# Transformer trunk layer: convolution, chunk mixing, feed-forward, gated embedding, final normalisation

A Trainium2 kernel in Tile, and a series of changes to it. Each change is traced through the code, then its result is given.

`plan()` lists groups of 128-by-128 weight blocks, and the kernel streams them through `raw` tiles, splits each into F32R high and low parts, and multiplies them on TensorE into three `acc` slots of PSUM. The 31-tap convolutions, their normalisation and the chunk mixing are queued as closures in `todo` and `urgent`; `deal()` traces some of them after every four weights, as a credit rate allows. VectorE runs the taps into `cv` tiles, ScalarE the activations, and results pass through shared tags such as `hd0`–`hd11`, `res`, `t` and the two-slot `misc` of PSUM. Semaphores follow from tile dependencies. A tile waits for its tag's slot to be released, and `keep_in_program_order` holds an instruction behind the one traced before it on its engine, which for a sample half-tap is its own prompt half.

## The inputs

The reference program's inputs, by name, type and shape:

~~~text
x_prompt: float32 [1, 512, 2048]
x_sample: float32 [8, 8, 2048]
p_prompt: float32 [1, 1, 512, 256]
p_sample: float32 [1, 8, 8, 256]
state_conv_a: float32 [1, 8, 30, 1024]
state_ffn_conv: float32 [1, 8, 2, 11264]
g_mix: float32 [1, 2048]
w_in: float32 [1, 2048, 4096]
w_dw_a: float32 [1, 31, 1024]
b_dw_a: float32 [1, 1024]
g_ln_a: float32 [1, 1024]
b_ln_a: float32 [1, 1024]
g_ln_v: float32 [1, 1024]
b_ln_v: float32 [1, 1024]
w_s: float32 [1, 8, 128, 128]
b_s: float32 [1, 8, 128]
w_out: float32 [1, 2048, 2048]
g_ffn: float32 [1, 2048]
w_up: float32 [1, 2048, 11264]
w_dw_f: float32 [1, 3, 11264]
b_dw_f: float32 [1, 11264]
w_down: float32 [1, 5632, 2048]
g_ple: float32 [1, 2048]
w_ple_gate: float32 [1, 2048, 2048]
w_ple_proj: float32 [1, 256, 2048]
g_final: float32 [2048]
~~~

## The kernel

This version passes the check below.

~~~python
from collections import deque
from contextlib import ExitStack
import concourse.bass as bass
import concourse.tile as tile
from concourse import mybir
from concourse._compat import with_exitstack
F32 = mybir.dt.float32
F32R = mybir.dt.float32r
AF = mybir.ActivationFunctionType
ALU = mybir.AluOpType
PSUM = bass.MemoryType.PSUM
P = 128
D = 2048
KT = D // P
SEQ = 512
DB, DS = 8, 8
HT = 288
TOK = 2 * HT
NA = 8
NB = 8
TAPS = 31
HIST = TAPS - 1
DFF = 5632
NF = DFF // P
DPLE = 256
EPS = 1e-6
EXT = DB * (2 + DS) + 2 + SEQ
RATE1, RATE2 = 1.4, 1.9
LAST = [14, 15]
LATE = [4, 5, 6, 7]
CHUNKS = [6, 6, 6, 6, 5, 5, 5, 5]
VEC = {}
_n = 0
for _name, _w in (("g_mix", KT), ("w_dw_a", NA * TAPS), ("b_dw_a", NA), ("g_ln_a", NA), ("b_ln_a", NA),
                  ("g_ffn", KT), ("w_dw_f", 2 * NF * 3), ("b_dw_f", 2 * NF), ("g_ple", KT), ("g_final", KT)):
    VEC[_name] = _n
    _n += _w
NVEC = _n
UNIT = 8
SUB = 4
def plan():
    groups = []
    def add(phase, w, outs, ks):
        groups.append((phase, [(w, m) for m in outs], list(ks)))
    ks = range(KT)
    def gate(i):
        return NA + i
    def val(i):
        return i
    def vee(j):
        return 3 * NA + j
    def you(j):
        return 2 * NA + j
    add("mix", "w_in", [gate(0), val(0), gate(1)], ks)
    add("mix", "w_in", [val(1)], ks)
    for i in range(2, NA):
        add("mix", "w_in", [vee(i - 2)], ks)
        add("mix", "w_in", [you(i - 2)], ks)
        add("mix", "w_in", [gate(i)], ks)
        add("mix", "w_in", [val(i)], ks)
    add("mix", "w_in", [vee(NB - 2)], ks)
    add("mix", "w_in", [you(NB - 2)], ks)
    add("mix", "w_in", [vee(NB - 1), you(NB - 1)], ks)
    early = [k for k in range(KT) if k not in LATE]
    add("out", "w_out", [0, 1, 2], early)
    for m in range(3, KT):
        add("out", "w_out", [m], early)
    add("out2", "w_out", [0, 1, 2], LATE)
    for m in range(3, KT):
        add("out2", "w_out", [m], LATE)
    j0 = 0
    for c, n in enumerate(CHUNKS):
        js = list(range(j0, j0 + n))
        j0 += n
        ups = [x for j in js for x in (j, NF + j)]
        if c == 0:
            add("up", "w_up", ups[:3], [k for k in early if k < KT - 1] + LATE + [KT - 1])
            ups = ups[3:]
        for m in ups:
            add("up", "w_up", [m], ks)
        add("down", "w_down", [0, 1, 2], js)
        for m in range(3, KT):
            add("down", "w_down", [m], js)
    add("ple", "w_ple_gate", [0, 1, 2], ks)
    for m in range(3):
        add("ple", "w_ple_proj", [m], range(DPLE // P))
    for m in range(3, KT):
        add("ple", "w_ple_proj", [m], range(DPLE // P))
        if m not in LAST:
            add("ple", "w_ple_gate", [m], ks)
    for m in LAST:
        add("tail", "w_ple_gate", [m], ks)
    return groups
def weight_order():
    return [(w, k, m) for _, outs, ks in plan() for k in ks for w, m in outs]
@with_exitstack
def trunk_kernel(ctx: ExitStack, tc: tile.TileContext, A, O):
    nc = tc.nc
    groups = plan()
    order = weight_order()
    n_w = len(order)
    assert n_w % UNIT == 0
    pool = ctx.enter_context(tc.tile_pool(name="sb", bufs=1))
    psum = ctx.enter_context(tc.tile_pool(name="ps", bufs=1, space=PSUM))
    def tl(shape, tag, name, bufs=1, dt=F32):
        return pool.tile(shape, dt, tag=tag, name=name, bufs=bufs)
    def tmp(name, shape=(P, 2, HT)):
        return tl(list(shape), "t", name, bufs=6)
    raws, parts = {}, {}
    def load_unit(u):
        if u in raws or u * UNIT >= n_w:
            return
        t = tl([P, UNIT * P], "raw", f"raw{u}", bufs=3)
        if u == 0:
            nc.sync.dma_start(t[:, : SUB * P], A["wstream"][u][:, : SUB * P])
            nc.sync.dma_start(t[:, SUB * P :], A["wstream"][u][:, SUB * P :])
        else:
            nc.sync.dma_start(t, A["wstream"][u])
        raws[u] = t
    def split_sub(s):
        if s in parts or s * SUB >= n_w:
            return
        u = s * SUB // UNIT
        load_unit(u)
        load_unit(u + 1)
        load_unit(u + 2)
        o = (s * SUB % UNIT) * P
        raw = raws[u][:, o : o + SUB * P]
        spare = s - (n_w // SUB - 4)
        if spare < 0:
            h = tl([P, SUB * P], "wh", f"wh{s}", bufs=4, dt=F32R)
            l = tl([P, SUB * P], "wl", f"wl{s}", bufs=4, dt=F32R)
        else:
            h = tl([P, SUB * P], f"hd{4 + 2 * spare}", f"wh{s}", dt=F32R)
            l = tl([P, SUB * P], f"hd{5 + 2 * spare}", f"wl{s}", dt=F32R)
        nc.scalar.activation(h, raw, AF.Copy)
        nc.vector.tensor_tensor(out=l, in0=raw, in1=h.bitcast(F32), op=ALU.subtract)
        parts[s] = (h, l)
    def weights(i):
        s, o = i // SUB, (i % SUB) * P
        for a in range(s, s + (4 if i >= 12 else 2)):
            split_sub(a)
        h, l = parts[s]
        return h[:, o : o + P], l[:, o : o + P]
    vec = tl([P, NVEC - KT], "vec", "vec")
    vec0 = tl([P, KT], "vec0", "vec0")
    nc.scalar.dma_start(vec0, A["vecs"][:, :KT])
    def v(name, i):
        if name == "g_mix":
            return vec0[:, i : i + 1]
        c = VEC[name] + i - KT
        return vec[:, c : c + 1]
    xh, xl = {}, {}
    def split_in(k, src, scale):
        h = tl([P, 2, HT], f"xh{k}", f"xh{k}", dt=F32R)
        l = tl([P, 2, HT], f"xl{k}", f"xl{k}", dt=F32R)
        if scale is None:
            nc.scalar.activation(h, src, AF.Copy)
            nc.vector.tensor_tensor(out=l, in0=src, in1=h.bitcast(F32), op=ALU.subtract)
        else:
            nc.scalar.activation(h, src, AF.Copy, scale=scale)
            nc.vector.scalar_tensor_tensor(out=l, in0=src, scalar=scale, in1=h.bitcast(F32),
                                           op0=ALU.mult, op1=ALU.subtract)
        xh[k], xl[k] = h, l
    ss = {}
    def add_square(src, first):
        if first:
            ss["t"] = tl([P, 2, HT], "ssq", "ssq")
            nc.scalar.activation(ss["t"], src, AF.Square)
        else:
            q = tmp("sq")
            nc.scalar.activation(q, src, AF.Square)
            nc.vector.tensor_tensor(out=ss["t"], in0=ss["t"], in1=q, op=ALU.add)
    def misc(shape, name):
        return psum.tile(shape, F32, tag="misc", name=name, bufs=2)
    def rms():
        r = tl([P, 2, HT], "r", "r")
        for h in range(2):
            ps = misc([P, HT], "rps")
            nc.tensor.matmul(ps, ones_d, ss["t"][:, h, :], start=True, stop=True)
            nc.scalar.activation(r[:, h, :], ps, AF.Sqrt, bias=eps_t)
            nc.vector.reciprocal(r[:, h, :], r[:, h, :])
        return r
    warm = tl([P, 1], "early", "warm", bufs=2)
    nc.vector.memset(warm, 1.0)
    nc.scalar.activation(warm, warm, AF.Square)
    x0 = []
    for k in range(KT):
        x0.append(tl([P, 2, HT], f"res{k}", f"x0_{k}"))
        nc.sync.dma_start(x0[k], A["xT"][k])
        if k < 3:
            load_unit(k)
    nc.sync.dma_start(vec, A["vecs"][:, KT:])
    ones_d = tl([P, P], "ones_d", "ones_d")
    nc.gpsimd.memset(ones_d, 1.0 / D)
    eps_t = tl([P, 1], "eps", "eps_t")
    nc.gpsimd.memset(eps_t, EPS)
    ones_h = tl([P, P], "ones_h", "ones_h")
    nc.gpsimd.memset(ones_h, 1.0 / P)
    cen = tl([P, P], "cen", "cen")
    nc.gpsimd.memset(cen, -1.0 / P)
    nc.gpsimd.affine_select(out=cen, in_=cen, pattern=[[-1, P]], compare_op=ALU.not_equal,
                            fill=1.0 - 1.0 / P, base=0, channel_multiplier=1)
    wsT, rows = [], {}
    def load_mixing():
        for q in range(2):
            t = tl([P, 4, P], f"hd{q}", f"wsT{q}")
            nc.sync.dma_start(t, A["wsT"][:, 4 * q : 4 * q + 4, :])
            nc.gpsimd.affine_select(out=t, in_=t, pattern=[[0, 4], [1, P]], compare_op=ALU.is_ge,
                                    fill=0.0, base=0, channel_multiplier=-1)
            wsT.append(t)
        wsb = tl([DB * DS, NB, DB * DS], "hd2", "wsb")
        nc.gpsimd.memset(wsb, 0.0)
        for b in range(DB):
            nc.sync.dma_start(wsb[b * DS : (b + 1) * DS, :, b * DS : (b + 1) * DS], A["wsT"][0:DS, :, 0:DS])
        nc.gpsimd.affine_select(out=wsb, in_=wsb, pattern=[[0, NB], [1, DB * DS]], compare_op=ALU.is_ge,
                                fill=0.0, base=0, channel_multiplier=-1)
        wsT.append(wsb)
        for n, (name, tag) in enumerate((("b_s", 3), ("g_ln_v", 5), ("b_ln_v", 7))):
            rows[name] = []
            for q in range(2):
                t = tl([P, 4, P], f"hd{tag + q}", f"{name}{q}")
                nc.sync.dma_start(t, A[name][4 * q : 4 * q + 4, :].rearrange("(o h) c -> o h c", o=1)
                                    .to_broadcast([P, 4, P]))
                rows[name].append(t)
    def row(name, h):
        return rows[name][h // 4][:, h % 4, :]
    todo, urgent = deque(), deque()
    state = {"credit": 0.0, "rate": 0.0}
    def deal():
        state["credit"] += state["rate"]
        while (urgent or todo) and state["credit"] > 0:
            cost, f = (urgent or todo).popleft()
            f()
            state["credit"] -= cost
        if not (urgent or todo):
            state["credit"] = min(state["credit"], 0.0)
    def flush():
        while urgent or todo:
            (urgent or todo).popleft()[1]()
    def halves(ap):
        return ap.rearrange("p (a b) -> p a b", a=2)
    def seqs(ap):
        return ap.rearrange("p a (b c) -> p a b c", c=DS)
    res, mix = {}, {}
    held = {}
    r = {}
    def gate_done(i, z):
        g = tmp(f"ag{i}")
        nc.vector.tensor_tensor(out=g, in0=z, in1=r["t"], op=ALU.mult)
        nc.scalar.activation(g, g, AF.Sigmoid)
        nc.vector.tensor_tensor(out=g, in0=g, in1=r["t"], op=ALU.mult)
        held["gate", i] = g
    def val_done(i, acc):
        g = held.pop(("gate", i))
        ep = tl([P, HIST + SEQ], f"hd{9 + i % 3}", f"ep{i}")
        es = tl([P, DB, HIST + DS], "es", f"es{i}", bufs=3)
        nc.gpsimd.memset(ep[:, :HIST], 0.0)
        nc.gpsimd.dma_start(es[:, :, :HIST], A["histA"][i])
        nc.vector.tensor_tensor(out=halves(ep[:, HIST:]), in0=acc[:, :, :256], in1=g[:, :, :256], op=ALU.mult)
        nc.vector.tensor_tensor(out=es[:, :, HIST:].rearrange("p (a b) c -> p a b c", a=2),
                                in0=seqs(acc[:, :, 256:HT]), in1=seqs(g[:, :, 256:HT]), op=ALU.mult)
        nc.gpsimd.dma_start(O["conv_a_prompt"][i], ep[:, SEQ:])
        nc.gpsimd.dma_start(O["conv_a_sample"][i], es[:, :, DS:])
        conv_a(i, ep, es)
    def conv_a(i, ep, es):
        box = {}
        def tap(k):
            w = v("w_dw_a", i * TAPS + k)
            if k == 0:
                box["c"] = tl([P, 2, HT], "cv", f"cv{i}", bufs=2)
                cp, cs = box["c"][:, :, :256], box["c"][:, :, 256:HT]
                b = v("b_dw_a", i)
                nc.vector.tensor_scalar(out=cp, in0=halves(ep[:, :SEQ]), scalar1=w, scalar2=b,
                                        op0=ALU.mult, op1=ALU.add)
                tc.keep_in_program_order(nc.vector.tensor_scalar(
                    out=seqs(cs), in0=es[:, :, :DS].rearrange("p (a b) c -> p a b c", a=2),
                    scalar1=w, scalar2=b, op0=ALU.mult, op1=ALU.add))
                return
            cp, cs = box["c"][:, :, :256], box["c"][:, :, 256:HT]
            nc.vector.scalar_tensor_tensor(out=cp, in0=halves(ep[:, k : k + SEQ]), scalar=w, in1=cp,
                                           op0=ALU.mult, op1=ALU.add)
            tc.keep_in_program_order(nc.vector.scalar_tensor_tensor(
                out=seqs(cs), in0=es[:, :, k : k + DS].rearrange("p (a b) c -> p a b c", a=2),
                scalar=w, in1=seqs(cs), op0=ALU.mult, op1=ALU.add))
        def centre(h):
            ps = misc([P, HT], "cen")
            nc.tensor.matmul(ps, cen, box["c"][:, h, :], start=True, stop=True)
            q = tl([P, HT], "q", "qa", bufs=4)
            nc.scalar.activation(q, ps, AF.Square)
            pv = misc([P, HT], "var")
            nc.tensor.matmul(pv, ones_h, q, start=True, stop=True)
            s = tl([P, HT], "q", "qs", bufs=4)
            nc.scalar.activation(s, pv, AF.Sqrt, bias=eps_t)
            nc.vector.reciprocal(s, s)
            if h == 0:
                box["y"] = tmp(f"ya{i}")
            nc.vector.tensor_tensor(out=box["y"][:, h, :], in0=ps, in1=s, op=ALU.mult)
        def fin():
            m = tl([P, 2, HT], f"hd{LATE.index(i)}" if i in LATE else f"res{i}", f"mix{i}")
            nc.scalar.activation(m, box["y"], AF.Silu, bias=v("b_ln_a", i), scale=v("g_ln_a", i))
            mix[i] = m
        for k in range(TAPS):
            todo.append((0.74, lambda k=k: tap(k)))
        todo.append((2.3, lambda: centre(0)))
        todo.append((2.3, lambda: centre(1)))
        todo.append((0.1, fin))
    def vee_done(j, acc):
        g = tmp(f"gv{j}")
        nc.vector.tensor_tensor(out=g, in0=acc[:, :, :HT], in1=r["t"], op=ALU.mult)
        gv = tmp(f"gw{j}", (P, TOK))
        nc.scalar.activation(halves(gv[:, :SEQ]), g[:, :, :256], AF.Gelu_apprx_tanh)
        nc.scalar.activation(halves(gv[:, SEQ:]), g[:, :, 256:], AF.Gelu_apprx_tanh)
        box = {}
        def norm():
            ps = misc([P, 4, P], "vps")
            pq = misc([DB * DS, P], "vpq")
            for c in range(4):
                nc.tensor.matmul(ps[:, c, :], gv[:, c * P : (c + 1) * P], cen, start=True, stop=True)
            nc.tensor.matmul(pq, gv[:, SEQ:], cen, start=True, stop=True)
            s = tl([P, 8], "vs", f"vs{j}", bufs=2)
            junk = tl([P, HT], "q", "junk", bufs=4)
            for c in range(4):
                nc.scalar.activation(junk[:, :P], ps[:, c, :], AF.Square, accum_out=s[:, c : c + 1])
            nc.scalar.activation(junk[: DB * DS, :P], pq, AF.Square, accum_out=s[: DB * DS, 4:5])
            for a in (s[:, :4], s[: DB * DS, 4:5]):
                nc.scalar.activation(a, a, AF.Sqrt, bias=eps_t[: a.shape[0]], scale=1.0 / P)
                nc.vector.reciprocal(a, a)
            vn = tl([P, 5, P], "vn", f"vn{j}", bufs=2)
            for c in range(4):
                nc.vector.scalar_tensor_tensor(out=vn[:, c, :], in0=ps[:, c, :], scalar=s[:, c : c + 1],
                                               in1=row("g_ln_v", j), op0=ALU.mult, op1=ALU.mult)
            vs = vn[: DB * DS, 4, :]
            nc.vector.scalar_tensor_tensor(out=vs, in0=pq, scalar=s[: DB * DS, 4:5],
                                           in1=row("g_ln_v", j)[: DB * DS], op0=ALU.mult, op1=ALU.mult)
            nc.vector.tensor_tensor(out=vn[:, :4, :], in0=vn[:, :4, :],
                                    in1=row("b_ln_v", j).unsqueeze(1).to_broadcast([P, 4, P]), op=ALU.add)
            nc.vector.tensor_tensor(out=vs, in0=vs, in1=row("b_ln_v", j)[: DB * DS], op=ALU.add)
            nc.gpsimd.dma_start(O["chunk_v_prompt"][:, j * P : (j + 1) * P], vn[:, 3, :])
            nc.gpsimd.dma_start(O["chunk_v_sample"][:, j * P : (j + 1) * P], vs)
            box["vn"] = vn
        held["vee", j] = (box, norm)
        urgent.append((2.5, norm))
    def you_done(j, acc):
        g = tmp(f"gu{j}")
        nc.vector.tensor_tensor(out=g, in0=acc[:, :, :HT], in1=r["t"], op=ALU.mult)
        nc.scalar.activation(g, g, AF.Gelu_apprx_tanh)
        box, _ = held.pop(("vee", j))
        def mixing():
            vn = box["vn"]
            ps = misc([P, 4, P], "mps")
            pq = misc([P, DB * DS], "mpq")
            for c in range(4):
                nc.tensor.matmul(ps[:, c, :], vn[:, c, :], wsT[j // 4][:, j % 4, :], start=True, stop=True)
            nc.tensor.matmul(pq, vn[: DB * DS, 4, :], wsT[2][:, j, :], start=True, stop=True)
            t = tmp(f"tm{j}")
            b = row("b_s", j)
            nc.vector.tensor_tensor(out=t[:, :, :256].rearrange("p a (b c) -> p a b c", c=P),
                                    in0=ps.rearrange("p (a b) c -> p a b c", a=2),
                                    in1=b.unsqueeze(1).unsqueeze(1).to_broadcast([P, 2, 2, P]), op=ALU.add)
            nc.vector.tensor_tensor(out=seqs(t[:, :, 256:HT]), in0=pq.rearrange("p (a b c) -> p a b c", a=2, c=DS),
                                    in1=b[:, :DS].unsqueeze(1).unsqueeze(1).to_broadcast([P, 2, 4, DS]), op=ALU.add)
            m = tl([P, 2, HT], f"res{NA + j}", f"mix{NA + j}")
            nc.vector.tensor_tensor(out=m, in0=t, in1=g, op=ALU.mult)
            mix[NA + j] = m
        urgent.append((2.1, mixing))
    hid = {}
    up = {}
    chunk = {}
    def up_done(m, acc):
        j = m % NF
        s = chunk["at"][m]
        e = tl([P, EXT], "t", f"ue{m}", bufs=6)
        nc.scalar.activation(e[:, :90].rearrange("p (b c) -> p b c", c=10)[:, :, :2], chunk["hist"][:, s], AF.Copy)
        es = e[:, :80].rearrange("p (a b c) -> p a b c", a=2, c=10)
        nc.vector.tensor_tensor(out=halves(e[:, 82:]), in0=acc[:, :, :256], in1=r["t"][:, :, :256], op=ALU.mult)
        nc.vector.tensor_tensor(out=es[:, :, :, 2:], in0=seqs(acc[:, :, 256:HT]),
                                in1=seqs(r["t"][:, :, 256:HT]), op=ALU.mult)
        nc.scalar.activation(chunk["last"][:, s, :8, :], e[:, :80].rearrange("p (b c) -> p b c", c=10)[:, :, 8:], AF.Copy)
        nc.scalar.activation(chunk["last"][:, s, 8, :], e[:, EXT - 2 :], AF.Copy)
        c = tl([P, EXT - 2], "t", f"uc{m}", bufs=6)
        nc.scalar.activation(c, e[:, 2:], AF.Identity, bias=v("b_dw_f", m), scale=v("w_dw_f", 3 * m + 2))
        for k in (1, 0):
            nc.vector.scalar_tensor_tensor(out=c, in0=e[:, k : k + EXT - 2], scalar=v("w_dw_f", 3 * m + k),
                                           in1=c, op0=ALU.mult, op1=ALU.add)
        if m < NF:
            nc.scalar.activation(c, c, AF.Silu)
            up[j] = c
            return
        g = up.pop(j)
        p = tmp(f"hp{j}")
        nc.vector.tensor_tensor(out=p[:, :, :256], in0=halves(g[:, 80:]), in1=halves(c[:, 80:]), op=ALU.mult)
        cut = lambda a: a[:, :80].rearrange("p (a b c) -> p a b c", a=2, c=10)[:, :, :, :DS]
        nc.vector.tensor_tensor(out=seqs(p[:, :, 256:]), in0=cut(g), in1=cut(c), op=ALU.mult)
        slot = chunk["slot"][j]
        h = tl([P, 2, HT], f"hd{2 * slot}", f"hh{j}", dt=F32R)
        l = tl([P, 2, HT], f"hd{2 * slot + 1}", f"hl{j}", dt=F32R)
        nc.scalar.activation(h, p, AF.Copy)
        nc.vector.tensor_tensor(out=l, in0=p, in1=h.bitcast(F32), op=ALU.subtract)
        hid[j] = (h, l)
    def begin_chunk(c):
        j0 = sum(CHUNKS[:c])
        n = CHUNKS[c]
        ms = [x for j in range(j0, j0 + n) for x in (j, NF + j)]
        chunk["at"] = {m: s for s, m in enumerate(ms)}
        chunk["slot"] = {j: j - j0 for j in range(j0, j0 + n)}
        hist = tl([P, 2 * n, DB + 1, 2], "hist", f"hist{c}", bufs=2)
        last = tl([P, 2 * n, DB + 1, 2], "last", f"last{c}", bufs=2)
        nc.gpsimd.memset(hist[:, :, DB, :], 0.0)
        tc.keep_in_program_order(nc.sync.dma_start(hist[:, :, :DB, :], A["histF"][:, 2 * j0 : 2 * (j0 + n)]))
        chunk["hist"], chunk["last"], chunk["j0"], chunk["n"] = hist, last, j0, n
    def end_chunk():
        j0, n = chunk["j0"], chunk["n"]
        nc.gpsimd.dma_start(O["ffn_conv"][:, 2 * j0 : 2 * (j0 + n)], chunk["last"])
    pending = []
    def splits(scale, done):
        while pending and pending[0] in res and pending[0] not in done:
            k = pending.pop(0)
            split_in(k, res[k], scale and v(scale, k))
    i_w = 0
    prev = None
    n_chunk = -1
    left = {}
    for _, outs, ks in groups:
        for o in outs:
            left[o] = left.get(o, 0) + 1
    ple = {}
    state["rate"] = RATE1
    last_of = {}
    for gi, (phase, outs, ks) in enumerate(groups):
        last_of[phase] = gi
    for gi, (phase, outs, ks) in enumerate(groups):
        w0 = outs[0][0]
        final = gi == last_of[phase]
        if phase == "out" and prev == "mix":
            while urgent or not all(k in mix for k in ks):
                (urgent or todo).popleft()[1]()
            state["rate"] = RATE2
            for k in ks:
                if k not in split_now:
                    split_in(k, mix[k], None)
        if phase == "out2" and prev == "out":
            while todo:
                todo.popleft()[1]()
            state["rate"] = 0.0
            for k in ks:
                split_in(k, mix[k], None)
            r.clear()
        if phase == "up" and prev == "out2":
            for k in LATE:
                split_in(k, res[k], v("g_ffn", k))
            r["t"] = rms()
        if phase == "up" and prev != "up":
            n_chunk += 1
            begin_chunk(n_chunk)
        if phase == "down" and prev == "up":
            end_chunk()
        if phase == "ple" and prev == "down":
            r["t"] = rms()
            for k in range(DPLE // P):
                pt = tmp(f"p{k}")
                nc.sync.dma_start(pt, A["pT"][k])
                h = tl([P, 2, HT], f"hd{2 * k}", f"ph{k}", dt=F32R)
                l = tl([P, 2, HT], f"hd{2 * k + 1}", f"pl{k}", dt=F32R)
                nc.scalar.activation(h, pt, AF.Copy)
                nc.vector.tensor_tensor(out=l, in0=pt, in1=h.bitcast(F32), op=ALU.subtract)
                ple[k] = (h, l)
        prev = phase
        if phase == "tail":
            break
        accs = [psum.tile([P, 2, 512], F32, tag="acc", name=f"acc{gi}_{n}", bufs=3) for n in range(len(outs))]
        xr = {}
        if phase == "out":
            for _, m in outs:
                xr[m] = tmp(f"xr{m}")
                nc.sync.dma_start(xr[m], A["xT"][m])
        split_now = set()
        if gi == 0:
            split_sub(0)
            split_in(0, x0[0], v("g_mix", 0))
            split_in(1, x0[1], v("g_mix", 1))
        for ki, k in enumerate(ks):
            if gi == 0 and k == 10:
                load_mixing()
            if w0 == "w_down":
                bh, bl = hid[k]
            elif w0 == "w_ple_proj":
                bh, bl = ple[k]
            else:
                bh, bl = xh[k], xl[k]
            for n, (w, m) in enumerate(outs):
                assert order[i_w] == (w, k, m)
                wh, wl = weights(i_w)
                i_w += 1
                st, sp = ki == 0, ki == len(ks) - 1
                for h in range(2):
                    nc.tensor.matmul(accs[n][:, h, :HT], wh, bh[:, h, :], start=st, stop=False)
                for h in range(2):
                    nc.tensor.matmul(accs[n][:, h, :HT], wh, bl[:, h, :], start=False, stop=False)
                for h in range(2):
                    nc.tensor.matmul(accs[n][:, h, :HT], wl, bh[:, h, :], start=False, stop=sp)
                if i_w % SUB == 0:
                    deal()
            if gi == 0:
                if k + 2 < KT:
                    split_in(k + 2, x0[k + 2], v("g_mix", k + 2))
                if k >= 2:
                    add_square(x0[k - 2], k == 2)
            if final and phase == "mix" and k in mix and k not in LATE:
                split_in(k, mix[k], None)
                split_now.add(k)
        first_gate = None
        if gi == 0:
            add_square(x0[KT - 2], False)
            add_square(x0[KT - 1], False)
            first_gate = tmp("ag_raw")
            nc.scalar.activation(first_gate, accs[0][:, :, :HT], AF.Copy)
            r["t"] = rms()
        for n, (w, m) in enumerate(outs):
            acc = accs[n]
            if w == "w_in":
                if m < NA:
                    val_done(m, acc)
                elif m < 2 * NA:
                    gate_done(m - NA, acc[:, :, :HT] if first_gate is None or n else first_gate)
                elif m < 3 * NA:
                    you_done(m - 2 * NA, acc)
                else:
                    vee_done(m - 3 * NA, acc)
            elif w == "w_out":
                if phase == "out":
                    res[m] = tl([P, 2, HT], f"res{m}", f"x1_{m}")
                    nc.vector.tensor_tensor(out=res[m], in0=acc[:, :, :HT], in1=xr[m], op=ALU.add)
                else:
                    nc.vector.tensor_tensor(out=res[m], in0=acc[:, :, :HT], in1=res[m], op=ALU.add)
                    if m not in LATE:
                        split_in(m, res[m], v("g_ffn", m))
                    add_square(res[m], m == 0)
            elif w == "w_up":
                up_done(m, acc)
            elif w == "w_down":
                nc.vector.tensor_tensor(out=res[m], in0=acc[:, :, :HT], in1=res[m], op=ALU.add)
                if n_chunk == len(CHUNKS) - 1:
                    split_in(m, res[m], v("g_ple", m))
                    add_square(res[m], m == 0)
            elif w == "w_ple_gate" and m not in held:
                g = tmp(f"pg{m}")
                nc.vector.tensor_tensor(out=g, in0=acc[:, :, :HT], in1=r["t"], op=ALU.mult)
                nc.scalar.activation(g, g, AF.Sigmoid)
                if ("proj", m) in held:
                    a = held.pop(("proj", m))
                    finish_ple = True
                    nc.vector.tensor_tensor(out=g, in0=a[:, :, :HT], in1=g, op=ALU.mult)
                else:
                    held["pgate", m] = g
                    finish_ple = False
            else:
                if ("pgate", m) in held:
                    g = held.pop(("pgate", m))
                    nc.vector.tensor_tensor(out=g, in0=acc[:, :, :HT], in1=g, op=ALU.mult)
                    finish_ple = True
                else:
                    held["proj", m] = acc
                    finish_ple = False
                    if m in LAST:
                        a = tmp(f"pp{m}")
                        nc.scalar.activation(a, acc[:, :, :HT], AF.Copy)
                        held["proj", m] = a
            if phase == "ple" and finish_ple:
                nc.vector.tensor_tensor(out=res[m], in0=res[m], in1=g, op=ALU.add)
                add_square(res[m], m == 0)
    accs = {m: psum.tile([P, 2, 512], F32, tag="acc", name=f"acc_{m}", bufs=3) for m in LAST}
    gates = {m: tmp(f"pg{m}") for m in LAST}
    squares = {m: tmp(f"sq{m}") for m in LAST}
    def gate_half(m, h, then=None):
        acc = accs[m]
        for k in range(KT):
            i = i_w + LAST.index(m) * KT + k
            assert order[i] == ("w_ple_gate", k, m)
            wh, wl = weights(i)
            nc.tensor.matmul(acc[:, h, :HT], wh, xh[k][:, h, :], start=k == 0, stop=False)
            nc.tensor.matmul(acc[:, h, :HT], wh, xl[k][:, h, :], start=False, stop=False)
            nc.tensor.matmul(acc[:, h, :HT], wl, xh[k][:, h, :], start=False, stop=k == KT - 1)
            if k == 9 and then is not None:
                then()
        with tc.high_priority(offset=400):
            gate_rest(m, h, acc)
    def gate_rest(m, h, acc):
        g = gates[m][:, h, :]
        nc.vector.tensor_tensor(out=g, in0=acc[:, h, :HT], in1=r["t"][:, h, :], op=ALU.mult)
        sig[m, h] = nc.scalar.activation(g, g, AF.Sigmoid).ins
        p = held["proj", m][:, h, :]
        nc.vector.tensor_tensor(out=p, in0=g, in1=p, op=ALU.mult)
        x = res[m][:, h, :]
        nc.vector.tensor_tensor(out=x, in0=x, in1=p, op=ALU.add)
        nc.scalar.activation(squares[m][:, h, :], x, AF.Square)
        if m == LAST[-1]:
            early = tl([P, 1], "early", f"early{h}", bufs=2)
            nc.scalar.activation(early, squares[m][:, h, :1], AF.Sqrt)
    def finish_half(h):
        ps = misc([P, HT], "rps")
        nc.tensor.matmul(ps, ones_d, ss["t"][:, h, :], start=True, stop=False)
        for m in LAST:
            nc.tensor.matmul(ps, ones_d, squares[m][:, h, :], start=False, stop=m == LAST[-1])
        f = tl([P, HT], "q", f"rf{h}", bufs=4)
        with tc.high_priority(offset=400):
            root = nc.scalar.activation(f, ps, AF.Sqrt, bias=eps_t).ins
            nc.vector.reciprocal(f, f)
        with tc.issue_after(root):
            scale_half(1, rest if h == 0 else LAST)
        for q in range(KT // 2):
            if h == 0:
                y = tl([P, 2, HT], "cv" if q % 2 else "vn", f"y{h}_{q}", bufs=2)
                for k in range(2):
                    x = res[2 * q + k][:, h, :]
                    nc.vector.tensor_tensor(out=y[:, k, :], in0=x, in1=f, op=ALU.mult)
            else:
                y = scaled[q]
                nc.vector.tensor_tensor(out=y, in0=y, in1=f.unsqueeze(1).to_broadcast([P, 2, HT]), op=ALU.mult)
            nc.sync.dma_start(O["yT"][2 * q : 2 * q + 2, :, h, :].rearrange("k p t -> p k t"), y)
    scaled, sig = {}, {}
    def scale_half(h, ks):
        for k in ks:
            x = res[k][:, h, :]
            if h == 0:
                o = x
            else:
                if k % 2 == 0:
                    tag, bufs = (f"hd{k // 2}", 1) if k < 8 else ("raw", 3) if k < 14 else ("cv", 2)
                    scaled[k // 2] = tl([P, 2, HT], tag, f"y1_{k // 2}", bufs=bufs)
                o = scaled[k // 2][:, k % 2, :]
            nc.scalar.activation(o, x, AF.Copy, scale=v("g_final", k))
    rest = range(KT - len(LAST))
    gate_half(LAST[0], 0)
    with tc.issue_after(sig[LAST[0], 0]):
        scale_half(0, rest)
    gate_half(LAST[1], 0)
    scale_half(0, LAST)
    gate_half(LAST[0], 1, lambda: finish_half(0))
    gate_half(LAST[1], 1)
    finish_half(1)
_OUTS = [("yT", (KT, P, 2, HT)), ("conv_a_prompt", (NA, P, HIST)), ("conv_a_sample", (NA, P, DB, HIST)),
         ("ffn_conv", (P, 2 * NF, DB + 1, 2)), ("chunk_v_prompt", (P, NB * P)), ("chunk_v_sample", (DB * DS, NB * P))]
def _tokens(prompt, sample):
    import numpy as np
    c = prompt.shape[-1]
    a = np.concatenate([prompt.reshape(2, 256, c), sample.reshape(2, 32, c)], axis=1)
    return np.ascontiguousarray(a.transpose(2, 0, 1)).reshape(c // P, P, 2, HT)
def kernel(**inputs):
    import numpy as np
    import concourse.bacc as _bacc
    import concourse.tile as _tile
    from concourse.bass_utils import run_bass_kernel_spmd as _run
    I = {k: np.asarray(a) for k, a in inputs.items()}
    W = {k: I[k][0] for k in ("w_in", "w_out", "w_up", "w_down", "w_ple_gate", "w_ple_proj")}
    stream = np.stack([W[w][k * P : (k + 1) * P, m * P : (m + 1) * P] for w, k, m in weight_order()])
    n = stream.shape[0]
    stream = np.ascontiguousarray(stream.reshape(n // UNIT, UNIT, P, P).transpose(0, 2, 1, 3))
    def chan(a):
        a = a.reshape(a.shape[:-1] + (-1, P))
        a = np.moveaxis(a, (-1, -2), (0, 1))
        return a.reshape(P, -1)
    vecs = np.concatenate([chan(I[k][0]) if k != "g_final" else chan(I[k]) for k in VEC], axis=1)
    arrays = {
        "wstream": stream.reshape(n // UNIT, P, UNIT * P),
        "vecs": np.ascontiguousarray(vecs),
        "xT": _tokens(I["x_prompt"][0], I["x_sample"]),
        "pT": _tokens(I["p_prompt"][0, 0], I["p_sample"][0]),
        "wsT": np.ascontiguousarray(I["w_s"][0].transpose(2, 0, 1)),
        "b_s": np.ascontiguousarray(I["b_s"][0]),
        "g_ln_v": np.ascontiguousarray(I["g_ln_v"][0].reshape(NB, P)),
        "b_ln_v": np.ascontiguousarray(I["b_ln_v"][0].reshape(NB, P)),
        "histA": np.ascontiguousarray(I["state_conv_a"][0].transpose(2, 0, 1)).reshape(NA, P, DB, HIST),
    }
    hf = I["state_ffn_conv"][0].transpose(2, 0, 1).reshape(2, NF, P, DB, 2)
    arrays["histF"] = np.ascontiguousarray(hf.transpose(2, 1, 0, 3, 4)).reshape(P, 2 * NF, DB, 2)
    nc = _bacc.Bacc("TRN2", target_bir_lowering=False, num_devices=1)
    A = {k: nc.dram_tensor(f"in_{k}", a.shape, F32, kind="ExternalInput").ap() for k, a in arrays.items()}
    O = {k: nc.dram_tensor(f"out_{k}", s, F32, kind="ExternalOutput").ap() for k, s in _OUTS}
    with _tile.TileContext(nc) as tc:
        trunk_kernel(tc, A, O)
    g = _run(nc, [{f"in_{k}": a for k, a in arrays.items()}], core_ids=[0]).results[0]
    g = {k: np.asarray(g[f"out_{k}"]) for k, _ in _OUTS}
    y = g["yT"].reshape(D, 2, HT).transpose(1, 2, 0)
    y_prompt = np.ascontiguousarray(y[:, :256]).reshape(1, SEQ, D)
    y_sample = np.ascontiguousarray(y[:, 256:]).reshape(DB, DS, D)
    cap = np.ascontiguousarray(g["conv_a_prompt"].reshape(NA * P, HIST).T)[None, None]
    cas = np.ascontiguousarray(g["conv_a_sample"].reshape(NA * P, DB, HIST).transpose(1, 2, 0))[None]
    f = g["ffn_conv"].reshape(P, NF, 2, DB + 1, 2).transpose(3, 4, 2, 1, 0).reshape(DB + 1, 2, 2 * DFF)
    ffp = np.ascontiguousarray(f[DB:])[None]
    ffs = np.ascontiguousarray(f[:DB])[None]
    cvp = np.ascontiguousarray(g["chunk_v_prompt"])[None, None]
    cvs = np.ascontiguousarray(g["chunk_v_sample"]).reshape(1, DB, DS, NB * P)
    return y_prompt, y_sample, cap, cas, ffp, ffs, cvp, cvs
~~~

## The check

Each version is built for the chip and then run in the instruction-level simulator with its race detector on. The run must end, and the outputs must be finite and agree with the reference within bounds. A version can fail by a data race (a PSUM bank conflict among them), a semaphore race, a deadlock, NaN or inf, wrong values, a read of memory that it has not written, or a refusal by the build. The simulator fills memory that was never written with NaN and refuses most reads of bytes that still belong to an earlier tile. Tile gives a tile its slot at its first write; tiles of one tag take their slots in the order in which the code first writes them, while other ready work may be reordered; a deadlock over slots is found when the kernel is built.

## Change 1, to the kernel above

~~~diff
--- before.py
+++ after.py
@@ -25,7 +25,7 @@
 DPLE = 256
 EPS = 1e-6
 EXT = DB * (2 + DS) + 2 + SEQ
-RATE1, RATE2 = 1.4, 1.9
+RATE1, RATE2 = 1.6, 2.0
 LAST = [14, 15]
 LATE = [4, 5, 6, 7]
 CHUNKS = [6, 6, 6, 6, 5, 5, 5, 5]
@@ -271,8 +271,8 @@
                 box["c"] = tl([P, 2, HT], "cv", f"cv{i}", bufs=2)
                 cp, cs = box["c"][:, :, :256], box["c"][:, :, 256:HT]
                 b = v("b_dw_a", i)
-                nc.vector.tensor_scalar(out=cp, in0=halves(ep[:, :SEQ]), scalar1=w, scalar2=b,
-                                        op0=ALU.mult, op1=ALU.add)
+                tc.keep_in_program_order(nc.vector.tensor_scalar(
+                    out=cp, in0=halves(ep[:, :SEQ]), scalar1=w, scalar2=b, op0=ALU.mult, op1=ALU.add))
                 tc.keep_in_program_order(nc.vector.tensor_scalar(
                     out=seqs(cs), in0=es[:, :, :DS].rearrange("p (a b) c -> p a b c", a=2),
                     scalar1=w, scalar2=b, op0=ALU.mult, op1=ALU.add))
~~~

The change raises `RATE1` and `RATE2` and wraps the prompt half of tap 0 in `conv_a` in `keep_in_program_order`. Two things are to be checked: whether the kept first write of `cv{i}` can get its `cv` slot without waiting on work ordered after it, and whether every `mix{i}` written to `hd0`–`hd3` can wait for the last `mixing` read of `wsT`, `wsb` and `b_s` there.

`cv` has two slots, so `cv{i}` takes that of `cv{i-2}`, last read by the matmul in `centre(1)`. `todo` is first-in first-out, so that read is traced before tap 0 of conv i. Keeping also holds tap 0 behind the VectorE instruction traced before it, often a `split_sub` subtract that waits for TensorE. Such a wait could need conv i only through `val_done(i+3)`, whose `ep` and `es` tiles take conv i's slots.

A conv costs 27.64 and a norm-mixing pair 4.6. `val_done(3)` to `val_done(7)` come with 48.4, 69.4, 90.4, 111.4 and 132.4 of conv work traced at rate 1.6; tap 0 of convs 0 to 4 starts at 0, 27.64, 55.28, 82.92 and 110.56. Every wait of a kept tap 0 therefore points to earlier work. Tap 30 of conv 4 is traced after `val_done(7)`, but its prompt half is not kept, so `ep7` can wait for it.

`mix4` and `mix7` replace `wsT0` and the first `b_s` tile, last read by `mixing(3)`, which is traced in group 16, long before conv 4 ends at 138.2. `mix5` and `mix6` replace `wsT1` and `wsb`, last read by `mixing(7)`. After the 116 deals that follow group 0 the conv work is 185.6 − 32.2 = 153.4, short of `fin` of conv 5 near 165.84. The `while urgent` loop of phase `out` traces `mixing(7)` first, so all four tiles wait only on earlier reads.

Verdict: it passes the check.

Result: the version passed the check.

## Change 2, on top of change 1

~~~diff
--- before.py
+++ after.py
@@ -25,7 +25,7 @@
 DPLE = 256
 EPS = 1e-6
 EXT = DB * (2 + DS) + 2 + SEQ
-RATE1, RATE2 = 1.6, 2.0
+RATE1, RATE2 = 1.7, 2.0
 LAST = [14, 15]
 LATE = [4, 5, 6, 7]
 CHUNKS = [6, 6, 6, 6, 5, 5, 5, 5]
@@ -197,10 +197,14 @@
     nc.gpsimd.memset(eps_t, EPS)
     ones_h = tl([P, P], "ones_h", "ones_h")
     nc.gpsimd.memset(ones_h, 1.0 / P)
+    ones_r = tl([P, P], "ones_r", "ones_r", dt=F32R)
+    nc.scalar.activation(ones_r, ones_h, AF.Copy)
     cen = tl([P, P], "cen", "cen")
     nc.gpsimd.memset(cen, -1.0 / P)
     nc.gpsimd.affine_select(out=cen, in_=cen, pattern=[[-1, P]], compare_op=ALU.not_equal,
                             fill=1.0 - 1.0 / P, base=0, channel_multiplier=1)
+    cen_r = tl([P, P], "cen_r", "cen_r", dt=F32R)
+    nc.scalar.activation(cen_r, cen, AF.Copy)
     wsT, rows = [], {}
     def load_mixing():
         for q in range(2):
@@ -252,6 +256,8 @@
         nc.vector.tensor_tensor(out=g, in0=g, in1=r["t"], op=ALU.mult)
         held["gate", i] = g
     def val_done(i, acc):
+        while i >= 3 and i - 3 not in mix:
+            todo.popleft()[1]()
         g = held.pop(("gate", i))
         ep = tl([P, HIST + SEQ], f"hd{9 + i % 3}", f"ep{i}")
         es = tl([P, DB, HIST + DS], "es", f"es{i}", bufs=3)
@@ -278,32 +284,51 @@
                     scalar1=w, scalar2=b, op0=ALU.mult, op1=ALU.add))
                 return
             cp, cs = box["c"][:, :, :256], box["c"][:, :, 256:HT]
-            nc.vector.scalar_tensor_tensor(out=cp, in0=halves(ep[:, k : k + SEQ]), scalar=w, in1=cp,
-                                           op0=ALU.mult, op1=ALU.add)
+            tc.keep_in_program_order(nc.vector.scalar_tensor_tensor(
+                out=cp, in0=halves(ep[:, k : k + SEQ]), scalar=w, in1=cp, op0=ALU.mult, op1=ALU.add))
             tc.keep_in_program_order(nc.vector.scalar_tensor_tensor(
                 out=seqs(cs), in0=es[:, :, k : k + DS].rearrange("p (a b) c -> p a b c", a=2),
                 scalar=w, in1=seqs(cs), op0=ALU.mult, op1=ALU.add))
-        def centre(h):
-            ps = misc([P, HT], "cen")
-            nc.tensor.matmul(ps, cen, box["c"][:, h, :], start=True, stop=True)
-            q = tl([P, HT], "q", "qa", bufs=4)
-            nc.scalar.activation(q, ps, AF.Square)
-            pv = misc([P, HT], "var")
-            nc.tensor.matmul(pv, ones_h, q, start=True, stop=True)
-            s = tl([P, HT], "q", "qs", bufs=4)
-            nc.scalar.activation(s, pv, AF.Sqrt, bias=eps_t)
-            nc.vector.reciprocal(s, s)
-            if h == 0:
-                box["y"] = tmp(f"ya{i}")
-            nc.vector.tensor_tensor(out=box["y"][:, h, :], in0=ps, in1=s, op=ALU.mult)
+        def scratch(n, name, dt=F32):
+            return tl([P, 2, HT], f"hd{5 + n}" if i in LATE else f"res{LATE[n]}", f"{name}{i}", dt=dt)
+        def parts_of(src):
+            h, l = scratch(0, "lnh", F32R), scratch(1, "lnl", F32R)
+            nc.scalar.activation(h, src, AF.Copy)
+            nc.vector.tensor_tensor(out=l, in0=src, in1=h.bitcast(F32), op=ALU.subtract)
+            box["parts"] = (h, l)
+        def summed(w, h, name):
+            ps = misc([P, HT], name)
+            for n in range(2):
+                nc.tensor.matmul(ps, w, box["parts"][n][:, h, :], start=n == 0, stop=n == 1)
+            return ps
+        def centre():
+            box["cc"] = scratch(2, "lnc")
+            for h in range(2):
+                nc.scalar.activation(box["cc"][:, h, :], summed(cen_r, h, "cen"), AF.Copy)
+        def square():
+            box["q"] = scratch(3, "lnq")
+            nc.scalar.activation(box["q"], box["cc"], AF.Square)
+            parts_of(box["q"])
+        def spread():
+            box["s"] = scratch(3, "lns")
+            for h in range(2):
+                nc.scalar.activation(box["s"][:, h, :], summed(ones_r, h, "var"), AF.Sqrt, bias=eps_t)
+        def norm(h):
+            x, f = box["cc"][:, h, :], box["s"][:, h, :]
+            nc.vector.reciprocal(f, f)
+            nc.vector.tensor_tensor(out=x, in0=x, in1=f, op=ALU.mult)
         def fin():
             m = tl([P, 2, HT], f"hd{LATE.index(i)}" if i in LATE else f"res{i}", f"mix{i}")
-            nc.scalar.activation(m, box["y"], AF.Silu, bias=v("b_ln_a", i), scale=v("g_ln_a", i))
+            nc.scalar.activation(m, box["cc"], AF.Silu, bias=v("b_ln_a", i), scale=v("g_ln_a", i))
             mix[i] = m
         for k in range(TAPS):
             todo.append((0.74, lambda k=k: tap(k)))
-        todo.append((2.3, lambda: centre(0)))
-        todo.append((2.3, lambda: centre(1)))
+        todo.append((1.5, lambda: parts_of(box["c"])))
+        todo.append((1.0, centre))
+        todo.append((1.5, square))
+        todo.append((1.0, spread))
+        todo.append((2.2, lambda: norm(0)))
+        todo.append((2.2, lambda: norm(1)))
         todo.append((0.1, fin))
     def vee_done(j, acc):
         g = tmp(f"gv{j}")
@@ -319,7 +344,7 @@
                 nc.tensor.matmul(ps[:, c, :], gv[:, c * P : (c + 1) * P], cen, start=True, stop=True)
             nc.tensor.matmul(pq, gv[:, SEQ:], cen, start=True, stop=True)
             s = tl([P, 8], "vs", f"vs{j}", bufs=2)
-            junk = tl([P, HT], "q", "junk", bufs=4)
+            junk = tl([P, HT], "q", "junk", bufs=2)
             for c in range(4):
                 nc.scalar.activation(junk[:, :P], ps[:, c, :], AF.Square, accum_out=s[:, c : c + 1])
             nc.scalar.activation(junk[: DB * DS, :P], pq, AF.Square, accum_out=s[: DB * DS, 4:5])
@@ -602,7 +627,7 @@
         nc.tensor.matmul(ps, ones_d, ss["t"][:, h, :], start=True, stop=False)
         for m in LAST:
             nc.tensor.matmul(ps, ones_d, squares[m][:, h, :], start=False, stop=m == LAST[-1])
-        f = tl([P, HT], "q", f"rf{h}", bufs=4)
+        f = tl([P, HT], "q", f"rf{h}", bufs=2)
         with tc.high_priority(offset=400):
             root = nc.scalar.activation(f, ps, AF.Sqrt, bias=eps_t).ins
             nc.vector.reciprocal(f, f)
~~~

The change rebuilds the `conv_a` normalisation on split F32R matmuls with scratch in `hd5`–`hd8` or `res4`–`res7`, and makes `val_done` drain `todo` until `mix[i - 3]` exists. Two things are to be checked: whether scratch can take `hd5`–`hd8` without `norm`'s remaining reads of `g_ln_v` and `b_ln_v` waiting on it through `misc`, and whether `cen_r` and `ones_r` hold their constants exactly.

`hd6` holds `g_ln_v1` and `hd8` holds `b_ln_v1`; `row` picks `rows[name][h // 4]`, so `norm` of j = 4 to 7 reads both. Conv 4 is in `LATE`, so its `lnh` and `lnl` go to `hd5` and `hd6`. The new loop in `val_done(7)`, after group 25, traces conv 4 through `fin`. The norms of j = 6 and 7 are queued only after groups 26 and 28.

`lnl4` therefore waits for `hd6` until those two norms have read `g_ln_v1`. The second matmul of `summed(cen_r, ...)` needs `lnl4`, so `lnc4`, `square` and the `var` tiles of `spread` wait too. `misc` has two slots, first written in code order: two `cen`, two `var`, then `vps` and `vpq` of j = 6. That norm cannot start before the `var` tiles, and they cannot start before `lnl4`. The circle is closed. `lnq4` has the same wait on `hd8`, but it is met later, since it reads `lnc4`.

`ones_r` is 1/128; `cen_r` holds −1/128 and 127/128, at most seven significant bits, so the copies are exact if F32R keeps that many. The slot circle alone stops the build.

Verdict: it deadlocks.

Result: the version deadlocked.

~~~text
DeadlockException: Deadlock detected!
Tile hist2_12049 (needed by I-12051, InstMemset from kernel.py::434) is waiting for a slot of tag 'hist' of pool 'sb' (bufs=2); all of that tag's slots are held by hist0_7439, hist1_9744.
Tile lnl4_4391 (needed by I-4393, InstTensorTensor from kernel.py::297) is waiting for a slot of tag 'hd6' of pool 'sb' (bufs=1); all of that tag's slots are held by g_ln_v1_453.
Tile wh132_5150 (needed by I-5152, InstActivation from kernel.py::136) is waiting for a slot of tag 'wh' of pool 'sb' (bufs=4); all of that tag's slots are held by wh128_4933, wh129_4973, wh130_5017, wh131_5114.
Tile acc29_1_5106 (needed by I-5124, InstMatmult from kernel.py::522) is waiting for a slot of tag 'acc' of pool 'ps' (bufs=3); all of that tag's slots are held by acc28_0_4733, acc28_1_4734, acc29_0_5105.
[cut]
~~~

## Change 3, on top of change 1

~~~diff
--- before.py
+++ after.py
@@ -25,7 +25,7 @@
 DPLE = 256
 EPS = 1e-6
 EXT = DB * (2 + DS) + 2 + SEQ
-RATE1, RATE2 = 1.6, 2.0
+RATE1, RATE2 = 1.65, 1.6
 LAST = [14, 15]
 LATE = [4, 5, 6, 7]
 CHUNKS = [6, 6, 6, 6, 5, 5, 5, 5]
@@ -278,8 +278,8 @@
                     scalar1=w, scalar2=b, op0=ALU.mult, op1=ALU.add))
                 return
             cp, cs = box["c"][:, :, :256], box["c"][:, :, 256:HT]
-            nc.vector.scalar_tensor_tensor(out=cp, in0=halves(ep[:, k : k + SEQ]), scalar=w, in1=cp,
-                                           op0=ALU.mult, op1=ALU.add)
+            tc.keep_in_program_order(nc.vector.scalar_tensor_tensor(
+                out=cp, in0=halves(ep[:, k : k + SEQ]), scalar=w, in1=cp, op0=ALU.mult, op1=ALU.add))
             tc.keep_in_program_order(nc.vector.scalar_tensor_tensor(
                 out=seqs(cs), in0=es[:, :, k : k + DS].rearrange("p (a b) c -> p a b c", a=2),
                 scalar=w, in1=seqs(cs), op0=ALU.mult, op1=ALU.add))
~~~

The change sets `RATE1` to 1.65 and `RATE2` to 1.6 and keeps the prompt half of every later `conv_a` tap in program order. Two things are to be checked: whether no kept tap waits, through the slots of `ep{i}`, `es{i}` or `cv{i}`, on a tap ordered after it, and whether every `mix[k]` exists before its `split_in` in phases `out` and `out2`.

`ep{i}` takes the `hd9`–`hd11` slot of `ep{i-3}`, and `es{i}`, with three slots, that of `es{i-3}`. The last read of each to be traced is the last tap of conv i−3. Taps cost 22.94 of a conv's 27.64, so the taps of convs 0 to 4 end at 22.94, 50.58, 78.22, 105.86 and 133.50.

At rate 1.65, less 4.6 per norm-mixing pair, `val_done(3)` to `val_done(7)` find 50.2, 72.0, 93.8, 115.6 and 137.4 of conv work traced. Each total is past the taps it needs, so no `ep` or `es` write waits on a tap traced after it. `cv{i}` follows `centre(1)` of conv i−2, earlier in `todo`. After group 28, 191.4 − 32.2 = 159.2 of conv work is traced, so `fin` of conv 5 still follows `mixing(7)`. The VectorE instruction in front of a kept tap therefore waits only on earlier work.

`out` first runs `while urgent or not all(k in mix for k in ks)`, so its twelve `ks` are in `mix` whatever the rate; group 28 splits early only under `k in mix`. `out2` first runs `while todo`, which traces every remaining `fin`, so `mix4` to `mix7` exist before their `split_in`. `RATE2` only moves work between those two loops.

Verdict: it passes the check.

Result: the version passed the check.

## Change 4, to the kernel above

~~~diff
--- before.py
+++ after.py
@@ -278,8 +278,8 @@
                     scalar1=w, scalar2=b, op0=ALU.mult, op1=ALU.add))
                 return
             cp, cs = box["c"][:, :, :256], box["c"][:, :, 256:HT]
-            nc.vector.scalar_tensor_tensor(out=cp, in0=halves(ep[:, k : k + SEQ]), scalar=w, in1=cp,
-                                           op0=ALU.mult, op1=ALU.add)
+            tc.keep_in_program_order(nc.vector.scalar_tensor_tensor(
+                out=cp, in0=halves(ep[:, k : k + SEQ]), scalar=w, in1=cp, op0=ALU.mult, op1=ALU.add))
             tc.keep_in_program_order(nc.vector.scalar_tensor_tensor(
                 out=seqs(cs), in0=es[:, :, k : k + DS].rearrange("p (a b) c -> p a b c", a=2),
                 scalar=w, in1=seqs(cs), op0=ALU.mult, op1=ALU.add))
@@ -581,7 +581,7 @@
             nc.tensor.matmul(acc[:, h, :HT], wh, xh[k][:, h, :], start=k == 0, stop=False)
             nc.tensor.matmul(acc[:, h, :HT], wh, xl[k][:, h, :], start=False, stop=False)
             nc.tensor.matmul(acc[:, h, :HT], wl, xh[k][:, h, :], start=False, stop=k == KT - 1)
-            if k == 9 and then is not None:
+            if k == 10 and then is not None:
                 then()
         with tc.high_priority(offset=400):
             gate_rest(m, h, acc)
@@ -603,11 +603,8 @@
         for m in LAST:
             nc.tensor.matmul(ps, ones_d, squares[m][:, h, :], start=False, stop=m == LAST[-1])
         f = tl([P, HT], "q", f"rf{h}", bufs=4)
-        with tc.high_priority(offset=400):
-            root = nc.scalar.activation(f, ps, AF.Sqrt, bias=eps_t).ins
-            nc.vector.reciprocal(f, f)
-        with tc.issue_after(root):
-            scale_half(1, rest if h == 0 else LAST)
+        nc.scalar.activation(f, ps, AF.Sqrt, bias=eps_t)
+        nc.vector.reciprocal(f, f)
         for q in range(KT // 2):
             if h == 0:
                 y = tl([P, 2, HT], "cv" if q % 2 else "vn", f"y{h}_{q}", bufs=2)
@@ -637,7 +634,10 @@
     gate_half(LAST[1], 0)
     scale_half(0, LAST)
     gate_half(LAST[0], 1, lambda: finish_half(0))
+    with tc.issue_after(sig[LAST[1], 0]):
+        scale_half(1, rest)
     gate_half(LAST[1], 1)
+    scale_half(1, LAST)
     finish_half(1)
 _OUTS = [("yT", (KT, P, 2, HT)), ("conv_a_prompt", (NA, P, HIST)), ("conv_a_sample", (NA, P, DB, HIST)),
          ("ffn_conv", (P, 2 * NF, DB + 1, 2)), ("chunk_v_prompt", (P, NB * P)), ("chunk_v_sample", (DB * DS, NB * P))]
~~~

The change keeps the prompt half of taps 1 to 30 in program order, moves `finish_half(0)` to `k == 10`, drops its priority block and issues `scale_half(1, ...)` from the tail. Two things are to be checked: whether the kept taps can run in traced order given the slots of `ep{i}`, `es{i}` and `cv{i}`, and whether each `scaled` tile reads final `res` values and gets its `hd`, `raw` or `cv` slot without a cycle.

`val_done(7)` follows 100 deals after group 0: 140 of credit less 27.6 for six norm-mixing pairs leaves 112.4, against 110.56 for convs 0 to 3. Only three taps of conv 4 are traced, yet `ep7` takes `hd10` from `ep4` and `es7` the slot of `es4`. After 116 such deals, 130.2 gives 27 taps. The first deal of `out` traces taps 27 to 29, the second tap 30.

Weight 516 comes before that second deal and traces the split of weights 528–531. The kept prompt half of tap 30 stays behind that split's VectorE subtract. Its `h` needs one of four `wh` slots, the oldest holding weights 512–515. Weight 514 multiplies into the third accumulator of `[0, 1, 2]`. Of three `acc` slots, two serve m = 0 and 1; the third is still `val_done(7)`'s, whose products await `ep7` and `es7`. Those await tap 30, so the circle closes.

In the tail, `rest` is final after phase `ple` and `LAST` after both `gate_half` calls; the `hd`, `raw` and `cv` predecessors of `scaled` have only earlier readers. That place holds, but the taps deadlock.

Verdict: it deadlocks.

Result: the version deadlocked.

~~~text
DeadlockException: Deadlock detected!
Tile hist2_11957 (needed by I-11959, InstMemset from kernel.py::409) is waiting for a slot of tag 'hist' of pool 'sb' (bufs=2); all of that tag's slots are held by hist0_7347, hist1_9652.
Tile ep7_4286 (needed by I-4288, InstMemset from kernel.py::258) is waiting for a slot of tag 'hd10' of pool 'sb' (bufs=1); all of that tag's slots are held by ep4_2536.
Tile es7_4287 (needed by I-4289, InstDMACopy from kernel.py::259) is waiting for a slot of tag 'es' of pool 'sb' (bufs=3); all of that tag's slots are held by es4_2537, es5_3113, es6_3699.
Tile cv6_5654 (needed by I-5655, InstTensorScalarPtr from kernel.py::274) is waiting for a slot of tag 'cv' of pool 'sb' (bufs=2); all of that tag's slots are held by cv4_4249, cv5_5138.
[cut]
~~~
